# First stage (norm and QKV projection): an early square-root activation on the scalar engine, and a new place for the Q/K transposes in the tensor engine's order

A Trainium2 kernel in raw Bass, reviewed for correctness before it was run.

## The reference

~~~python
import jax, jax.numpy as jnp
from jax import lax
import numpy as np
D_MODEL = 1024
BATCH = 1
SEQ = 512
DEPTH = 1
DEC_BATCH = 1
DEC_SEQ = 1024
PAST_LEN = 128
GRID_W = 64
N_Q_HEADS = 8
N_KV_HEADS = 2
GQA_GROUP = N_Q_HEADS // N_KV_HEADS
HEAD_DIM = 64
ATTN_WIDTH = N_Q_HEADS * HEAD_DIM
KV_WIDTH = N_KV_HEADS * HEAD_DIM
ROPE_THETA = 10000.0
Q_BLOCK = 128
M_HEADS = 4
M_HEAD_DIM = 128
M_WIDTH = M_HEADS * M_HEAD_DIM
M_CHUNK = 64
N_GATE_PRE = 4 * M_HEADS
D_FF = 2816
CONV_W = 3
EPS = 1e-6
IN_SIZES = (ATTN_WIDTH, KV_WIDTH, KV_WIDTH,
            M_WIDTH, M_WIDTH, M_WIDTH, M_WIDTH,
            N_GATE_PRE,
            D_MODEL, D_MODEL)
D_IN = ATTN_WIDTH + 2 * KV_WIDTH + 4 * M_WIDTH + N_GATE_PRE + 2 * D_MODEL
kernel_name = "hybrid_axial_gqa_mlstm_convffn_encoder"
def rmsnorm(x, g):
    xf = x.astype(jnp.float32)
    y = xf * lax.rsqrt(jnp.mean(xf * xf, axis=-1, keepdims=True) + EPS) * g.astype(jnp.float32)
    return y.astype(x.dtype)
def axial_angles(S):
    rows = S // GRID_W
    r = jnp.repeat(jnp.arange(rows, dtype=jnp.float32), GRID_W)
    c = jnp.tile(jnp.arange(GRID_W, dtype=jnp.float32), rows)
    n_pairs_axis = HEAD_DIM // 4
    freq = ROPE_THETA ** (-jnp.arange(n_pairs_axis, dtype=jnp.float32) / n_pairs_axis)
    ang = jnp.concatenate([r[:, None] * freq, c[:, None] * freq], axis=-1)
    return jnp.cos(ang), jnp.sin(ang)
def apply_rope(x, cos, sin):
    B, S, H, dh = x.shape
    xf = x.astype(jnp.float32).reshape(B, S, H, dh // 2, 2)
    x0, x1 = xf[..., 0], xf[..., 1]
    c, s = cos[None, :, None, :], sin[None, :, None, :]
    out = jnp.stack([x0 * c - x1 * s, x0 * s + x1 * c], axis=-1)
    return out.reshape(B, S, H, dh).astype(x.dtype)
def axial_gqa(q, k, v, q_norm, k_norm):
    B, S, _ = q.shape
    q = rmsnorm(q.reshape(B, S, N_Q_HEADS, HEAD_DIM), q_norm)
    k = rmsnorm(k.reshape(B, S, N_KV_HEADS, HEAD_DIM), k_norm)
    v = v.reshape(B, S, N_KV_HEADS, HEAD_DIM)
    cos, sin = axial_angles(S)
    q = apply_rope(q, cos, sin)
    k = apply_rope(k, cos, sin)
    q = q.reshape(B, S, N_KV_HEADS, GQA_GROUP, HEAD_DIM).transpose(0, 2, 3, 1, 4) * (HEAD_DIM ** -0.5)
    k = k.transpose(0, 2, 1, 3)
    v = v.transpose(0, 2, 1, 3)
    nb = S // Q_BLOCK
    qb = q.reshape(B, N_KV_HEADS, GQA_GROUP, nb, Q_BLOCK, HEAD_DIM).transpose(3, 0, 1, 2, 4, 5)
    def block(qblk):
        s = jnp.einsum('bkgqd,bksd->bkgqs', qblk, k).astype(jnp.float32)
        p = jax.nn.softmax(s, axis=-1).astype(v.dtype)
        return jnp.einsum('bkgqs,bksd->bkgqd', p, v)
    o = lax.map(block, qb)
    return o.transpose(1, 0, 4, 2, 3, 5).reshape(B, S, ATTN_WIDTH)
def mlstm_scan(q, k, v, li, lf):
    B, H, S, dk = q.shape
    dv = v.shape[-1]
    L = M_CHUNK
    N = S // L
    def chunks(a):
        return jnp.moveaxis(a.reshape((B, H, N, L) + a.shape[3:]), 2, 0)
    tri = jnp.tril(jnp.ones((L, L), dtype=bool))
    def step(carry, inp):
        C, n, m = carry
        qc, kc, vc, ic, fc = inp
        b = jnp.cumsum(fc, axis=-1)
        Dm = jnp.where(tri, b[..., :, None] - b[..., None, :] + ic[..., None, :], -jnp.inf)
        inter = b + m[..., None]
        mt = jnp.maximum(jnp.max(Dm, axis=-1), inter)
        W = jnp.exp(Dm - mt[..., None]) * jnp.einsum('bhtd,bhsd->bhts', qc, kc)
        dec = jnp.exp(inter - mt)
        num = jnp.einsum('bhts,bhse->bhte', W, vc) + dec[..., None] * jnp.einsum('bhtd,bhde->bhte', qc, C)
        den = jnp.sum(W, axis=-1) + dec * jnp.einsum('bhtd,bhd->bht', qc, n)
        h = num / jnp.maximum(jnp.abs(den), jnp.exp(-mt))[..., None]
        bL = b[..., -1]
        ws = bL[..., None] - b + ic
        m_new = jnp.maximum(bL + m, jnp.max(ws, axis=-1))
        a = jnp.exp(bL + m - m_new)
        w = jnp.exp(ws - m_new[..., None])
        C = a[..., None, None] * C + jnp.einsum('bhs,bhsd,bhse->bhde', w, kc, vc)
        n = a[..., None] * n + jnp.einsum('bhs,bhsd->bhd', w, kc)
        return (C, n, m_new), h
    init = (jnp.zeros((B, H, dk, dv), jnp.float32), jnp.zeros((B, H, dk), jnp.float32),
            jnp.zeros((B, H), jnp.float32))
    _, hs = lax.scan(step, init, (chunks(q), chunks(k), chunks(v), chunks(li), chunks(lf)))
    return jnp.moveaxis(hs, 0, 2).reshape(B, H, S, dv)
def bidir_mlstm(q, k, v, o, gate_pre, b_if, mlstm_norm):
    B, S, _ = q.shape
    def heads(a):
        return a.astype(jnp.float32).reshape(B, S, M_HEADS, M_HEAD_DIM).transpose(0, 2, 1, 3)
    qh, kh, vh = heads(q), heads(k) * (M_HEAD_DIM ** -0.5), heads(v)
    g = (gate_pre.astype(jnp.float32) + b_if.astype(jnp.float32)).reshape(B, S, 4, M_HEADS)
    g = g.transpose(2, 0, 3, 1)
    i_f, lf_f = g[0], jax.nn.log_sigmoid(g[1])
    i_b, lf_b = g[2], jax.nn.log_sigmoid(g[3])
    h_f = mlstm_scan(qh, kh, vh, i_f, lf_f)
    flip = lambda a: jnp.flip(a, axis=2)
    h_b = flip(mlstm_scan(flip(qh), flip(kh), flip(vh), flip(i_b), flip(lf_b)))
    h = (h_f + h_b).transpose(0, 2, 1, 3)
    h = rmsnorm(h, mlstm_norm.reshape(M_HEADS, M_HEAD_DIM)).reshape(B, S, M_WIDTH)
    return (h * jax.nn.sigmoid(o.astype(jnp.float32))).astype(q.dtype)
def dwconv_centred(g, w, b):
    S = g.shape[1]
    gp = jnp.pad(g, ((0, 0), (CONV_W // 2, CONV_W // 2), (0, 0)))
    out = gp[:, 0:S] * w[0]
    for j in range(1, CONV_W):
        out = out + gp[:, j:j + S] * w[j]
    return out + b
def block_layer(x, norm_mix_pre, w_in, b_if, q_norm, k_norm, mlstm_norm, w_attn_o, w_mlstm_o,
                w_out, norm_mix_post, norm_ffn_pre, w_up, conv_w, conv_b, w_down, norm_ffn_post):
    h = rmsnorm(x, norm_mix_pre)
    z = h @ w_in
    idx = [int(i) for i in np.cumsum(IN_SIZES)[:-1]]
    aq, ak, av, mq, mk, mv, mo, gate_pre, ga, gm = jnp.split(z, idx, axis=-1)
    a_out = axial_gqa(aq, ak, av, q_norm, k_norm) @ w_attn_o
    m_out = bidir_mlstm(mq, mk, mv, mo, gate_pre, b_if, mlstm_norm) @ w_mlstm_o
    merged = jax.nn.sigmoid(ga) * a_out + jax.nn.sigmoid(gm) * m_out
    x = x + rmsnorm(merged @ w_out, norm_mix_post)
    h = rmsnorm(x, norm_ffn_pre)
    u = h @ w_up
    gate, val = u[..., :D_FF], u[..., D_FF:]
    gate = dwconv_centred(gate, conv_w, conv_b)
    y = (jax.nn.gelu(gate, approximate=True) * val) @ w_down
    return x + rmsnorm(y, norm_ffn_post)
def setup_inputs(seed: int = 0) -> dict:
    key = jax.random.key(seed)
    ks = jax.random.split(key, 24)
    f32 = jnp.float32
    def w(k, shape, fan_in):
        return jax.random.normal(k, shape, f32) * (fan_in ** -0.5)
    def gain(k, shape):
        return 1.0 + 0.05 * jax.random.normal(k, shape, f32)
    kb = jax.random.split(ks[17], 4)
    fbias = jnp.linspace(3.0, 6.0, M_HEADS, dtype=f32)
    b_if = jnp.concatenate([
        0.1 * jax.random.normal(kb[0], (M_HEADS,), f32),
        fbias + 0.1 * jax.random.normal(kb[1], (M_HEADS,), f32),
        0.1 * jax.random.normal(kb[2], (M_HEADS,), f32),
        fbias + 0.1 * jax.random.normal(kb[3], (M_HEADS,), f32)])
    b_if = jnp.tile(b_if[None], (DEPTH, 1))
    return {
        "x_prompt": jax.random.normal(ks[0], (BATCH, SEQ, D_MODEL), f32),
        "x_sample": jax.random.normal(ks[1], (DEC_BATCH, DEC_SEQ, D_MODEL), f32),
        "norm_mix_pre": gain(ks[2], (DEPTH, D_MODEL)),
        "w_in": w(ks[3], (DEPTH, D_MODEL, D_IN), D_MODEL),
        "b_if": b_if,
        "q_norm": gain(ks[4], (DEPTH, HEAD_DIM)),
        "k_norm": gain(ks[5], (DEPTH, HEAD_DIM)),
        "mlstm_norm": gain(ks[6], (DEPTH, M_WIDTH)),
        "w_attn_o": w(ks[7], (DEPTH, ATTN_WIDTH, D_MODEL), ATTN_WIDTH),
        "w_mlstm_o": w(ks[8], (DEPTH, M_WIDTH, D_MODEL), M_WIDTH),
        "w_out": w(ks[9], (DEPTH, D_MODEL, D_MODEL), D_MODEL),
        "norm_mix_post": gain(ks[10], (DEPTH, D_MODEL)),
        "norm_ffn_pre": gain(ks[11], (DEPTH, D_MODEL)),
        "w_up": w(ks[12], (DEPTH, D_MODEL, 2 * D_FF), D_MODEL),
        "conv_w": w(ks[13], (DEPTH, CONV_W, D_FF), CONV_W),
        "conv_b": 0.01 * jax.random.normal(ks[14], (DEPTH, D_FF), f32),
        "w_down": w(ks[15], (DEPTH, D_FF, D_MODEL), D_FF),
        "norm_ffn_post": gain(ks[16], (DEPTH, D_MODEL)),
    }
def reference(x_prompt, x_sample, norm_mix_pre, w_in, b_if, q_norm, k_norm, mlstm_norm,
              w_attn_o, w_mlstm_o, w_out, norm_mix_post, norm_ffn_pre, w_up, conv_w, conv_b,
              w_down, norm_ffn_post):
    def trunk(x):
        for l in range(DEPTH):
            x = block_layer(x, norm_mix_pre[l], w_in[l], b_if[l], q_norm[l], k_norm[l],
                            mlstm_norm[l], w_attn_o[l], w_mlstm_o[l], w_out[l], norm_mix_post[l],
                            norm_ffn_pre[l], w_up[l], conv_w[l], conv_b[l], w_down[l],
                            norm_ffn_post[l])
        return x
    y_prompt = trunk(x_prompt)
    y_sample = trunk(x_sample)
    return (y_prompt, y_sample)
_drawn_inputs = setup_inputs
def setup_inputs(seed=0):
    import zlib
    import numpy as np
    out = dict(_drawn_inputs(seed))
    spreads = {}
    factors = {'q_norm': 8.0, 'k_norm': 8.0, 'conv_b': 8.0, 'mlstm_norm': 2.683}
    for name, (base, spread) in spreads.items():
        noise = np.random.default_rng([zlib.crc32(name.encode()), seed]).standard_normal(out[name].shape)
        drawn = base * np.exp(spread * noise) if base else spread * noise
        out[name] = __import__('jax').numpy.asarray(drawn.astype(out[name].dtype))
    for name, factor in factors.items():
        out[name] = (out[name] * factor).astype(out[name].dtype)
    return out
~~~

## The kernel before

This version passed the check below.

Parts that the change does not touch are left out, as marked.

~~~python
from contextlib import ExitStack
import concourse.bass as bass
from concourse import mybir
F32 = mybir.dt.float32
F32R = mybir.dt.float32r
ACT = mybir.ActivationFunctionType
ALU = mybir.AluOpType
AX_X = mybir.AxisListType.X
P = 128
D = 1024
KD = D // P
SEG_TILES = (4, 8)
NT = sum(SEG_TILES)
TOK = NT * P
CH = 512
NCH = TOK // CH
GRID_W = 64
HEAD = 64
NQ, NKV = 8, 2
QK = (NQ + NKV) * HEAD
QKV = QK + NKV * HEAD
NHEADS_QK = NQ + NKV
MH, MD = 4, 128
MW = MH * MD
FF = 2816
NFF = FF // P
CONV_W = 3
EPS = 1e-6
COL_M = QKV
COL_O = COL_M + 3 * MW
COL_GATE = COL_O + MW
N_GATE = 4 * MH
COL_GA = COL_GATE + N_GATE
Q_SCALE = HEAD ** -0.5
NEG = -1.0e30
SEG_OF_CHUNK = [(0, 4), (4, 12), (4, 12)]
A_GROUPS = 4
# ... lines 38 to 46 left out
def norm_and_qkv(nc, k):
    with ExitStack() as ctx:
        def sb(name, shape, dt=F32):
            return ctx.enter_context(nc.sbuf_tensor(name, shape, dt))
        used = []
        def sem(name):
            used.append(ctx.enter_context(nc.semaphore(name)))
            return used[-1]
        fill = k.fill
        WQ = QKV + N_GATE
# ... lines 57 to 70 left out
        g_pad = sb("gate_cols", [P, 2, P])
        qk_n = sb("qk_n", [P, NHEADS_QK, HEAD])
        rot_a = sb("rot_a", [P, NHEADS_QK, HEAD // 2])
        rot_b = sb("rot_b", [P, NHEADS_QK, HEAD // 2])
        qk_r = sb("qk_r", [P, NHEADS_QK, HEAD])
        qkT_hi, qkT_lo = (sb(f"qkT_{s}", [P, 2, QK // P, P], F32R) for s in ("hi", "lo"))
        stat = sb("stat", [P, 8])
        qstat = sb("qstat", [P, 4, NHEADS_QK])
        pT2 = ctx.enter_context(nc.psum_tensor("pT", [P, 2, CH], F32))
        pT = pT2[:, :, :].rearrange("p b (a t) -> p (b a) t", t=P)
        fill.pZ = pT2
        pQ = ctx.enter_context(nc.psum_tensor("pQ", [P, 2, D], F32))
        pR = ctx.enter_context(nc.psum_tensor("pR", [P, KD, P], F32))
        gain_in, const_in = sem("mix_gain_in"), sem("const_in")
        w_in = [sem(f"qkv_w_in{b}") for b in range(4)]
        w_hi_done, w_split = sem("qkv_w_hi_done"), sem("qkv_w_split")
        x_in = [sem(f"x_in{b}") for b in range(2)]
        squared, rooted, rs_ready = sem("squared"), sem("rooted"), sem("rs_ready")
        x_scaled, x_turned = sem("x_scaled_s"), sem("x_turned")
        h_hi_done, h_lo_done = sem("h_hi_done"), sem("h_lo_done")
        h_out, v_out, qkT_out = ([sem(f"{n}{b}") for b in range(2)] for n in ("h_out", "v_out", "qkT_out"))
        qkv_done, qk_squared, qk_summed = sem("qkv_done"), sem("qk_squared"), sem("qk_summed")
        qk_rooted, qk_rs, qk_normed = sem("qk_rooted"), sem("qk_rs"), sem("qk_normed")
        v_copied, v_split, gates_placed = sem("v_copied"), sem("v_split_a"), sem("gates_placed")
        qk_gained, half_a, qk_rot = sem("qk_gained"), sem("half_a"), sem("qk_rot")
        qk_turned, qkT_copied, qkT_split = sem("qk_turned"), sem("qkT_copied"), sem("qkT_split")
        gates_kept, gates_zero = sem("gates_kept"), sem("gates_zero")
        rot_free, gain_scaled = sem("rot_free"), sem("q_gain_scaled")
        block = ctx.enter_context(nc.Block())
        wv = k.w_in.rearrange("(t p) n -> t p n", p=P)
        tile_of_h = [x.rearrange("(a p) t -> p a t", p=P) for x in (k.h_hi, k.h_lo)]
        tile_of_qk = [x.rearrange("(a p) t -> p a t", p=P) for x in (k.qk_hi, k.qk_lo)]
        def cols(t):
            return slice(t * P, (t + 1) * P)
        def h_tile(t):
            if t < CH // P:
                return fill.h_hi[:, 0:KD, cols(t)], fill.h_lo[:, 0:KD, cols(t)]
            return h_hi[t % 2][:, :, :], h_lo[t % 2][:, :, :]
        @block.sync
        def _(sp):
            def load_x(t):
                if t >= 2:
                    sp.wait_ge(x_scaled, t - 1)
                    sp.wait_ge(squared, t - 1)
                sp.dma_start(x_t[:, t % 2, :], k.x[cols(t), :]).then_inc(x_in[t % 2], 16)
            def load_w(kt):
                if kt >= 4:
                    sp.wait_ge(w_split, kt - 3)
                sp.dma_start(raw[:, kt % 4, 0:QKV], wv[kt, :, 0:QKV]).then_inc(w_in[kt % 4], 16)
                sp.dma_start(raw[:, kt % 4, QKV:WQ], wv[kt, :, COL_GATE:COL_GATE + N_GATE]).then_inc(w_in[kt % 4], 16)
            def store_h(t):
                sp.wait_ge(h_lo_done, t + 1)
                sp.dma_start(tile_of_h[0][:, :, cols(t)], h_tile(t)[0].bitcast(F32)).then_inc(h_out[t % 2], 16)
                sp.dma_start(tile_of_h[1][:, :, cols(t)], h_tile(t)[1].bitcast(F32)).then_inc(h_out[t % 2], 16)
            def store_v(t):
# ... lines 126 to 165 left out
        def _(act):
            def statistics(t):
# ... lines 168 to 171 left out
                act.activation(xs[:, b, :], x_t[:, b, :], ACT.Square,
                               accum_out=stat[:, b:b + 1]).then_inc(squared, 1)
                act.wait_ge(squared, t + 1)
                act.activation(stat[:, 2 + b:3 + b], stat[:, b:b + 1], ACT.Sqrt, scale=1.0 / D,
                               bias=k.eps[:, 0:1]).then_inc(rooted, 1)
            def keep_hi(t):
# ... lines 178 to 182 left out
            def qk_stats(t):
                b = t % 2
                act.wait_ge(qkv_done, t + 1)
                if t:
                    act.wait_ge(qk_summed, t)
                act.activation(qk_sq[:, :, :].rearrange("p h d -> p (h d)"), pQ[:, b, 0:QK],
                               ACT.Square).then_inc(qk_squared, 1)
                if t >= 2:
                    act.wait_ge(v_out[b], 32 * (t // 2))
                act.activation(v_hi[:, b, :], pQ[:, b, QK:QKV], ACT.Copy).then_inc(v_copied, 1)
                if t >= 2:
                    act.wait_ge(qk_turned, t - 1)
                else:
                    act.wait_ge(gates_zero, 1)
                act.activation(g_pad[:, b, :].rearrange("p (a d n) -> p d a n", a=2, d=2)[:, :, :, 0:MH],
                               pQ[:, b, QKV:WQ].rearrange("p (d a n) -> p d a n", d=2, a=2),
                               ACT.Copy).then_inc(gates_placed, 1)
                act.wait_ge(qk_summed, t + 1)
                act.activation(qstat[:, 1, :], qstat[:, 0, :], ACT.Sqrt, scale=1.0 / HEAD,
                               bias=k.eps[:, 0:1]).then_inc(qk_rooted, 1)
            def keep_qkT(t):
                act.wait_ge(qk_turned, t + 1)
                if t >= 2:
                    act.wait_ge(qkT_out[t % 2], 32 * (t // 2))
                act.activation(qkT_hi[:, t % 2, :, :], pR[:, 0:QK // P, :], ACT.Copy).then_inc(qkT_copied, 1)
                act.activation(k.gates[:, cols(t)], pR[:, QK // P, :], ACT.Copy).then_inc(gates_kept, 1)
            def w_high(kt):
                act.wait_ge(w_in[kt % 4], 32 * (kt // 4 + 1))
                act.activation(wq_hi[:, kt, :], raw[:, kt % 4, :], ACT.Copy).then_inc(w_hi_done, 1)
            act.dma_start(gain[:, :], k.norm_mix_pre.partition_broadcast(P)).then_inc(gain_in, 16)
            statistics(0)
            w_high(0)
            statistics(1)
            w_high(1)
            keep_hi(0)
            w_high(2)
            w_high(3)
            keep_hi(1)
            for kt in range(4, KD):
                w_high(kt)
            statistics(2)
            for t in range(NT):
                if t + 2 < NT:
                    keep_hi(t + 2)
                qk_stats(t)
                if t + 3 < NT:
                    statistics(t + 3)
                if t:
                    keep_qkT(t - 1)
                if t in (6, 8):
                    fill.high(act, (t - 6) // 2)
            fill.keep(act, 0)
            fill.high(act, 2)
            keep_qkT(NT - 1)
            for g in range(1, A_GROUPS):
                fill.keep(act, g)
                fill.high(act, g + 2)
        @block.vector
        def _(dve):
# ... lines 242 to 245 left out
            def scale(t):
                b = t % 2
                dve.wait_ge(rooted, t + 1)
                dve.reciprocal(stat[:, 4 + b:5 + b], stat[:, 2 + b:3 + b]).then_inc(rs_ready, 1)
                dve.wait_ge(rs_ready, t + 1)
                if t >= 2:
                    dve.wait_ge(x_turned, t - 1)
                dve.scalar_tensor_tensor(out=xs[:, b, :], in0=x_t[:, b, :], scalar=stat[:, 4 + b:5 + b],
                                         in1=gain[:, :], op0=ALU.mult, op1=ALU.mult).then_inc(x_scaled, 1)
            def keep_lo(t):
# ... lines 256 to 295 left out
            for h0, h1, g, factor in ((0, NQ, 0, Q_SCALE), (NQ, NHEADS_QK, 1, 1.0)):
                dve.tensor_scalar(qk_gain[:, h0:h1, :], head_gain[:, g:g + 1, :].to_broadcast([P, h1 - h0, HEAD]),
                                  factor, None, ALU.mult).then_inc(gain_scaled, 1)
            dve.wait_ge(gain_scaled, 2)
            for t in range(NT):
# ... lines 301 to 320 left out
                c_row, s_row = (a[:, t:t + 1, :].to_broadcast([P, NHEADS_QK, HEAD // 2]) for a in (cos, sin))
                pool.wait_ge(qk_gained, t + 1)
                if t:
                    pool.wait_ge(qk_rot, 2 * t)
                pool.tensor_tensor(rot_a[:, :, :], x0, c_row, ALU.mult).then_inc(half_a, 1)
                pool.tensor_tensor(rot_b[:, :, :], x1, s_row, ALU.mult).then_inc(half_a, 1)
                pool.wait_ge(half_a, 3 * t + 2)
                if t:
                    pool.wait_ge(qk_turned, t)
                pool.tensor_tensor(turned[:, :, :, 0], rot_a[:, :, :], rot_b[:, :, :],
                                   ALU.subtract).then_inc(qk_rot, 1)
                pool.wait_ge(qk_rot, 2 * t + 1)
                pool.tensor_tensor(rot_a[:, :, :], x0, s_row, ALU.mult).then_inc(half_a, 1)
                pool.tensor_tensor(rot_b[:, :, :], x1, c_row, ALU.mult).then_inc(rot_free, 1)
                pool.wait_ge(half_a, 3 * t + 3)
                pool.wait_ge(rot_free, t + 1)
                pool.tensor_tensor(turned[:, :, :, 1], rot_a[:, :, :], rot_b[:, :, :],
                                   ALU.add).then_inc(qk_rot, 1)
        @block.tensor
        def _(pe):
            def turn_x(t):
                pe.wait_ge(x_scaled, t + 1)
                if t:
                    pe.wait_ge(h_lo_done, t)
                for kt in range(KD):
                    last = pe.transpose(pT[:, kt, :], xs[:, t % 2, kt * P:(kt + 1) * P], k.ident[:, :])
                last.then_inc(x_turned, 1)
            def project(t):
                b = t % 2
                pe.wait_ge(h_lo_done, t + 1)
                if t >= 2:
                    pe.wait_ge(qk_normed, t - 1)
                    pe.wait_ge(v_split, t - 1)
                    pe.wait_ge(gates_placed, t - 1)
                for c0, c1 in ((0, CH), (CH, WQ)):
                    for kt in range(KD):
                        if not t:
                            pe.wait_ge(w_split, kt + 1)
                        last = mm3(pe, pQ[:, b, c0:c1], h_tile(t)[0][:, kt, :], h_tile(t)[1][:, kt, :],
                                   wq_hi[:, kt, c0:c1], wq_lo[:, kt, c0:c1], kt == 0, kt == KD - 1)
                last.then_inc(qkv_done, 1)
            def turn_qk(t):
                pe.wait_ge(qk_rot, 2 * t + 2)
                pe.wait_ge(gates_placed, t + 1)
                if t:
                    pe.wait_ge(qkT_split, t)
                    pe.wait_ge(gates_kept, t)
                for a in range(QK // P):
                    pe.transpose(pR[:, a, :], qk_r[:, 2 * a:2 * a + 2, :].rearrange("p h d -> p (h d)"),
                                 k.ident[:, :])
                pe.transpose(pR[:, QK // P, :], g_pad[:, t % 2, :], k.ident[:, :]).then_inc(qk_turned, 1)
            turn_x(0)
            turn_x(1)
            project(0)
            for t in range(NT):
                if t + 2 < NT:
                    turn_x(t + 2)
                if t == NT - 1:
                    fill.run(pe, KD)
                if t:
                    turn_qk(t - 1)
                if t + 1 < NT:
                    project(t + 1)
            fill.run(pe, 2 * KD)
            turn_qk(NT - 1)
            fill.run(pe, KD * A_GROUPS - fill.begun)
    return used
def units_by_slot(n, slots, front=0):
    out = [(i + 1) * (n - front) // slots - i * (n - front) // slots for i in range(slots)]
    out[0] += front
    return out
class Projection:
    RAW, OUT, SLOTS, PASS = 2, 4, 10, 16
    def __init__(self, nc, ctx, k):
        def sb(name, shape, dt=F32):
            return ctx.enter_context(nc.sbuf_tensor(name, shape, dt))
        def sem(name):
            return ctx.enter_context(nc.semaphore(name))
        self.k, self.slots, self.pZ, self.begun, self.asked = k, self.SLOTS, None, 0, self.KEPT
        self.groups = 2 * NCH * self.PASS
        self.raw = sb("win_raw", [P, 2, KD, P])
        self.w_hi, self.w_lo = sb("win_hi", [P, 2, KD, P], F32R), sb("win_lo", [P, 2, KD, P], F32R)
        self.h_hi, self.h_lo = sb("hT_hi", [P, self.slots, CH], F32R), sb("hT_lo", [P, self.slots, CH], F32R)
        self.z_st = sb("z_st", [P, self.OUT, CH])
        self.w_in, self.z_out = [sem(f"win_in{b}") for b in range(2)], [sem(f"z_out{b}") for b in range(self.OUT)]
        self.h_in = [sem(f"hT_in{b}") for b in range(self.slots)]
        self.hi_done, self.split = sem("win_hi_done"), sem("win_split")
        self.product, self.kept, self.h_free = sem("z_product"), sem("z_kept"), sem("hT_free")
    KEPT = KD
    def ends(self, start, units):
# ... lines 411 to 430 left out
    def load_h(self, sp, j):
        cc, kt = divmod(j, KD)
        c, s = cc % NCH, j % self.slots
        if j >= self.slots:
            c0, kt0 = divmod(j - self.slots, KD)
            if kt0 == KD - 1:
                sp.wait_ge(self.product, (c0 + 1) * self.PASS)
            else:
                sp.wait_ge(self.h_free, (KD - 1) * c0 + kt0 + 1)
        for x, dst in ((self.k.h_hi, self.h_hi), (self.k.h_lo, self.h_lo)):
            sp.dma_start(dst[:, s, :].bitcast(F32), x[kt * P:(kt + 1) * P, c * CH:(c + 1) * CH]).then_inc(self.h_in[s], 16)
    def load_ready(self, sp, done):
        while self.asked < 2 * NCH * KD and (self.asked < self.slots or self.frees(self.asked) < done):
            self.load_h(sp, self.asked)
            self.asked += 1
# ... lines 446 to 472 left out
    def unit(self, pe, x):
# ... lines 474 to 477 left out
        if kt == 0:
            pe.wait_ge(self.split, g + 1)
            if g >= 2:
                pe.wait_ge(self.kept, g - 1)
        if i == 0 and j >= self.KEPT:
            pe.wait_ge(self.h_in[s], 32 * (j // self.slots + (0 if s < self.KEPT else 1)))
        done = mm3(pe, self.pZ[:, b, :], self.w_hi[:, b, kt, :], self.w_lo[:, b, kt, :],
# ... lines 485 to 493 left out
def attention(nc, k):
    with ExitStack() as ctx:
        def sb(name, shape, dt=F32):
            return ctx.enter_context(nc.sbuf_tensor(name, shape, dt))
        used = []
        def sem(name):
            used.append(ctx.enter_context(nc.semaphore(name)))
# ... lines 501 to 503 left out
        fill.pZ = ctx.enter_context(nc.psum_tensor("pZ_a", [P, 2, CH], F32))
        UNITS = [(g, c, NQ // NKV * g + j) for g in range(NKV) for c in range(NCH) for j in range(NQ // NKV)]
        KT = [SEG_OF_CHUNK[c][1] - SEG_OF_CHUNK[c][0] for _, c, _ in UNITS]
        STEPS = [(u, s) for u in range(len(UNITS)) for s in range(KT[u] // 2)]
        NU, NS = len(UNITS), len(STEPS)
        FIRST = [STEPS.index((u, 0)) for u in range(NU)] + [NS]
        LEAD = 4
        PIECES = [[] for _ in range(NS + LEAD)]
        BEGUN = [0]
# ... lines 513 to 518 left out
        START, LAST_PART = KD * A_GROUPS, (4, 6, 6)
        DUE = units_by_slot(fill.groups // 2 * KD - START, NS + LEAD, front=6)
        ENDS = fill.ends(START, DUE + [sum(LAST_PART)])
# ... lines 522 to 532 left out
        R = 64
# ... lines 534 to 537 left out
        pS = ctx.enter_context(nc.psum_tensor("pS", [P, 2, CH], F32))
        pM = ctx.enter_context(nc.psum_tensor("pM", [P, 2, CH], F32))
        pD = ctx.enter_context(nc.psum_tensor("pDen", [P, CH], F32))
        pO = ctx.enter_context(nc.psum_tensor("pO", [P, CH], F32))
# ... lines 542 to 568 left out
        M_ORDER = []
# ... lines 570 to 572 left out
        M_AT = {x: m for m, x in enumerate(M_ORDER)}
# ... lines 574 to 581 left out
        SCANS_FROM = 10
# ... lines 583 to 585 left out
        def _(sp):
# ... lines 587 to 621 left out
            for i in slots():
                for u in starting(i + 2):
                    if u >= 1 and u + 2 < NU:
                        load_q(u + 2)
                if i == seg1:
# ... lines 627 to 674 left out
        def _(act):
# ... lines 676 to 696 left out
            def gate_parts(n):
# ... lines 698 to 708 left out
                elif n == 4:
                    act.wait_ge(g_act, 4)
                    act.activation(t0[:, :], t1[:, :], ACT.Ln, bias=k.one[0:R, 0:1]).then_inc(g_act, 1)
            for i in slots():
                if i + 1 >= 0 and i + 1 < NS:
                    exp(i + 1)
                if i + 1 >= 0 and i + 1 < NS:
                    keep_hi(i + 1)
                for u in starting(i + 3):
# ... lines 718 to 735 left out
        def _(dve):
            def reduce(u, p):
# ... lines 738 to 741 left out
                if n == 1:
                    if u and p == 0:
                        dve.wait_ge(m_turned, u)
                    dve.tensor_reduce(tops[:, qb, H2:H2 + 1], pM[:, piece_bank(at), :], AX_X, ALU.max).then_inc(reduced, 1)
# ... lines 746 to 787 left out
            def scan(out_t, data1, op1, n):
# ... lines 789 to 792 left out
                else:
                    rev = slice(s1 - 1, s0 - 1 if s0 else None, -1)
                    dve.tensor_tensor_scan(out_t[32:64, rev], g_ones[32:64, 0:s1 - s0], data1[32:64, rev], 0.0,
                                           ALU.mult, op1).then_inc(g_dve, 1)
            def gate_scans(n):
# ... lines 798 to 810 left out
                elif n == 10:
                    dve.wait_ge(g_dve, 10)
                    dve.tensor_scalar(gf[:, :], t0[:, :], -1.0, None, ALU.mult).then_inc(g_dve, 1)
                elif n == 11:
                    dve.wait_ge(g_dve, 11)
# ... lines 816 to 821 left out
            for i in slots():
                if i + 1 >= 0 and i + 1 < NS:
                    keep_lo(i + 1)
                for u in ending(i - 2):
# ... lines 826 to 836 left out
                for u in ending(i):
                    add_halves(u)
                if i >= SCANS_FROM and (i - SCANS_FROM) % 2 == 0:
                    gate_scans((i - SCANS_FROM) // 2)
            for g in ended_before(NS):
# ... lines 842 to 854 left out
        def _(pe):
            def project(n):
                fill.run(pe, n)
            def piece(u, p):
# ... lines 859 to 886 left out
            def weigh(i):
# ... lines 888 to 894 left out
                for a, kt in enumerate(keys(u, step)):
                    cols = slice(a * CH, (a + 1) * CH)
                    pe.matmul(pO[:, :], v_both[:, kt, :], p_hi[:, i % 3, cols], start=step == 0 and a == 0, stop=False)
                    last = pe.matmul(pO[:, :], v_both[:, kt, :], p_lo[:, i % 3, cols], start=False,
                                     stop=2 * step + a == KT[u] - 1)
# ... lines 900 to 920 left out
            for i in slots():
                due = DUE[i + LEAD]
                project(due - 2 * (due // 3))
                if i == -LEAD:
                    pe.wait_ge(fixed, 2)
# ... lines 926 to 928 left out
                if i >= 0:
                    weigh(i)
                project(due // 3)
                if i + 2 >= 0 and i + 2 < NS:
                    scores(i + 2)
                for u in ending(i - 1):
# ... lines 935 to 938 left out
                for u, p in PIECES[i + LEAD][:half_done]:
                    piece(u, p)
                project(due // 3)
                for u, p in PIECES[i + LEAD][half_done:]:
                    piece(u, p)
            project(LAST_PART[0])
            sums(NU - 1)
            project(LAST_PART[1])
            turn_inverse(NU - 1)
            project(LAST_PART[2])
            pe.wait_ge(exped, 2 * NS)
            pe.wait_ge(g_dve, 12)
# ... lines 951 to 953 left out
def mlstm(nc, k):
    with ExitStack() as ctx:
        def sb(name, shape, dt=F32):
            return ctx.enter_context(nc.sbuf_tensor(name, shape, dt))
        used = []
        def sem(name):
            used.append(ctx.enter_context(nc.semaphore(name)))
            return used[-1]
        fill = k.fill
        fill.pZ = ctx.enter_context(nc.psum_tensor("pZ_m", [P, 2, CH], F32))
        RING, MRING = 3, 4
# ... lines 965 to 984 left out
        pS = ctx.enter_context(nc.psum_tensor("pMS", [P, 2, CH], F32))
        pN = ctx.enter_context(nc.psum_tensor("pMN", [P, 2, CH], F32))
        pV = ctx.enter_context(nc.psum_tensor("pMV", [P, 2, 4, MD], F32))
# ... lines 988 to 1002 left out
        STEPS = [(c, i) for c in range(NCH) for i in range(*SEG_OF_CHUNK[c])]
        ONE = []
        for s, (c, i) in enumerate(STEPS):
            r = i - 4 * c
            if r <= 3:
                ONE.append((s, 0, max(r, 0), 4, r if r >= 0 else None))
            if r >= 0:
                ONE.append((s, 1, 0, min(r, 3) + 1, r if r <= 3 else None))
        NS, NI = len(STEPS), len(ONE)
        LAST = [max(m for m, x in enumerate(ONE) if STEPS[x[0]][0] == c) for c in range(NCH)]
        ITEMS = [(n, m) for n in range(MH) for m in range(NI)]
        FIRST = [n * NI + min(m for m, x in enumerate(ONE) if x[0] == s) for n in range(MH) for s in range(NS)]
        DIAG = [x for x, (n, m) in enumerate(ITEMS) if ONE[m][4] is not None]
        PREPARE = {3: 1, 6: 2, 16: 0}
        SUMS, DENOMINATOR, TURN, DIVIDE = 1, 2, 3, 4
        SQUARES, ROOT, NORM, NORM_TURN, GATE = 5, 6, 7, 7, 9
        TAIL = GATE
        FIRST_WAY = {}
        for x, (n, m) in enumerate(ITEMS):
            FIRST_WAY.setdefault((NCH * n + STEPS[ONE[m][0]][0], ONE[m][1]), x)
        START = fill.begun
        SLOTS = len(ITEMS) + TAIL
        DUE = units_by_slot(fill.groups * KD - START - 2 * TAIL, len(ITEMS), front=10) + [2] * TAIL
        ENDS = fill.ends(START, DUE)
# ... lines 1027 to 1093 left out
        def _(pool):
# ... lines 1095 to 1129 left out
            for x in range(SLOTS):
                while asked < len(DIAG) and DIAG[asked] <= x + 2:
                    mask(asked)
                    asked += 1
                if x < len(ITEMS):
                    add_up(x)
                for j in after(x, ROOT):
                    pool.wait_ge(squared, 4 * (j + 1))
                    if j:
                        pool.wait_ge(n_scaled, j)
                    pool.tensor_scalar(ss[:, :], ss[:, :], MD * EPS, None, ALU.add).then_inc(guarded, 1)
                    pool.wait_ge(guarded, j + 1)
                    pool.tensor_tensor(rs[:, :], ss[:, :], power[:, :], ALU.pow).then_inc(rooted, 1)
# ... lines 1143 to 1145 left out
        def _(act):
# ... lines 1147 to 1156 left out
            def decays(x):
# ... lines 1158 to 1165 left out
                if x == first_of(chunk(x)):
                    act.wait_ge(neg_in[c], 32 * (n + 1))
                if diag is not None:
                    y = DIAG.index(x)
                    act.wait_ge(masked, y + 1)
                    last = act.activation(w_all[:, x % RING, diag * P:(diag + 1) * P], negA_m[:, y % MRING, :],
                                          ACT.Exp, bias=bias)
                for lo, hi in ((b0, b1),) if diag is None else ((b0, diag), (diag + 1, b1)):
                    if lo < hi:
                        last = act.activation(w_all[:, x % RING, lo * P:hi * P],
# ... lines 1176 to 1214 left out
        def _(dve):
            def prepare(j):
# ... lines 1217 to 1220 left out
                tiles = slice(4 * c, 4 * c + 4)
                dve.tensor_scalar(a_head[:, :, tiles], k.a_col[:, :, tiles, n], 1.0, None, ALU.mult).then_inc(a_ready, 1)
                dve.wait_ge(hi_qk, 2 * (j + 1))
                dve.scalar_tensor_tensor(out=k_lo[:, cut(c)], in0=raw[:, b, 1, :], scalar=MD ** -0.5,
# ... lines 1225 to 1297 left out
            dve.wait_ge(gain_in, 16 * MH)
            dve.tensor_scalar(half_gain[:, :], gain[:, :], 0.5 * MD ** 0.5, None, ALU.mult).then_inc(gain_half, 1)
            for x in range(SLOTS):
                if x + 1 < len(ITEMS):
# ... lines 1302 to 1322 left out
        def _(pe):
            def project(n):
                fill.run(pe, n)
            def prepare(j):
# ... lines 1327 to 1345 left out
            def weigh(x):
# ... lines 1347 to 1352 left out
                first = x == FIRST_WAY[j, d]
                if first and j:
                    pe.wait_ge(copied_b if d else copied_f, j)
                cols = slice(b0 * P, b1 * P)
# ... lines 1357 to 1388 left out
            for x in range(len(ITEMS)):
                for j in made_ready(x):
                    ready_at[j] = x
            project(DUE[0] - 6)
            prepare(0)
            project(6)
            pe.wait_ge(fixed, 2)
            scores(0)
            scores(1)
            for x in range(SLOTS):
# ... lines 1399 to 1401 left out
                if x >= len(ITEMS):
                    project(due)
                else:
                    for j in made_ready(x):
                        prepare(j)
                    project(due - due // 2)
                    n, m = ITEMS[x]
                    t = NS * n + ONE[m][0]
                    if FIRST[t] == x and t + 2 < NS * MH:
                        scores(t + 2)
                    weigh(x)
                    project(due // 2)
                for j in after(x, SUMS):
                    denominators(j)
# ... lines 1416 to 1418 left out
def late_half(nc, k):
    with ExitStack() as ctx:
        def sem(name):
            return ctx.enter_context(nc.semaphore(name))
        X_hi, X_lo = k.b_hi, k.b_lo
        KB = MW // P
        def allocate(stack):
            def sb(name, shape, dt=F32):
                return stack.enter_context(nc.sbuf_tensor(name, shape, dt))
            return sb
        with ExitStack() as first:
# ... lines 1430 to 1443 left out
            post, pre = sb("post_gain", [P, D]), sb("pre_gain", [P, D])
            stat = sb("o_stat", [P, 8])
            ffn_raw = sb("ffn_raw", [P, 2, D])
            g_hi, g_lo = sb("wg_hi", [P, KD, P], F32R), sb("wg_lo", [P, KD, P], F32R)
# ... lines 1448 to 1453 left out
        GP = TOK + 4
# ... lines 1455 to 1459 left out
        with ExitStack() as banks:
            pY = banks.enter_context(nc.psum_tensor("pY", [P, 2, D], F32))
            with ExitStack() as only_merge:
                pB = only_merge.enter_context(nc.psum_tensor("pB", [P, 2, 2, CH], F32))
            pT = banks.enter_context(nc.psum_tensor("pHT", [P, KD, P], F32))
            pN = banks.enter_context(nc.psum_tensor("pNormed", [P, D], F32))
        pG = ctx.enter_context(nc.psum_tensor("pG", [P, NCH, CH], F32))
        pV = ctx.enter_context(nc.psum_tensor("pVal", [P, NCH, CH], F32))
        pD = ctx.enter_context(nc.psum_tensor("pD", [P, 2, CH], F32))
# ... lines 1469 to 1483 left out
        XR = 4
# ... lines 1485 to 1493 left out
        HALVES = [(h, kt) for h in range(D // CH) for kt in range(KD)]
        WO_AT = {f: (2 * (f - 1), 2 * (f - 1) + 1) for f in range(1, 5)}
        MERGED = NCH * KD
        PAD_AT = [1, 3 + CH, 3 + 2 * CH]
        NEEDS = [1, 3, 3]
        NDT = NT * (D // CH)
# ... lines 1500 to 1515 left out
        def _(sp):
# ... lines 1517 to 1580 left out
            def load(at, b, src, first=False):
                if not first:
                    sp.wait_ge(s.wsplit, at)
                sp.dma_start(ffn_raw[:, b, :] if src is None else src[0](ffn_raw[:, b, :]), src[1]).then_inc(s.raw_in[b], 16)
            def gate_value(f, odd, first=False):
                at = 3 * f
# ... lines 1587 to 1639 left out
        def _(act):
# ... lines 1641 to 1646 left out
            def post_root(t):
# ... lines 1648 to 1650 left out
                else:
                    act.wait_ge(mixed, 2 * MERGED)
                act.activation(pN[:, :], pY[:, t % 2, :], ACT.Square, accum_out=stat[:, 0:1]).then_inc(a_stat, 1)
                act.wait_ge(a_stat, 4 * t + 1)
                act.activation(stat[:, 1:2], stat[:, 0:1], ACT.Sqrt, scale=1.0 / D, bias=k.eps[:, 0:1]).then_inc(a_stat, 1)
            def pre_root(t):
                act.wait_ge(x1_done, t + 1)
                act.dma_start(k.x1[cols(t), :], x_t[:, t % 2, :]).then_inc(x1_out[t % 2], 16)
                act.activation(pN[:, :], x_t[:, t % 2, :], ACT.Square, accum_out=stat[:, 3:4]).then_inc(a_stat, 1)
                act.wait_ge(a_stat, 4 * t + 3)
                act.activation(stat[:, 4:5], stat[:, 3:4], ACT.Sqrt, scale=1.0 / D, bias=k.eps[:, 0:1]).then_inc(a_stat, 1)
            def keep_hi(t):
                act.wait_ge(turned, t + 1)
# ... lines 1664 to 1691 left out
            def gelus(f):
                for c in range(NCH):
                    at = NCH * f + c
                    wait_apart(act, k, s.conv_s, 3 * at + 3 + 1)
                    wait_apart(act, k, s.act_l, at + 1)
                    b = conv_b[:, bass.ds(f, 1)] if not isinstance(f, int) else conv_b[:, f:f + 1]
                    act.activation(gelu[:, :], conv[:, :], ACT.Gelu_apprx_tanh, bias=b).then_inc(s.gelu_done, 1)
                    act.wait_ge(s.act_f32, at + 2)
# ... lines 1700 to 1705 left out
            for t in range(NT):
# ... lines 1707 to 1710 left out
                act.wait_ge(squared, t + 1)
                act.activation(f_stat[:, 1, t:t + 1], f_stat[:, 0, t:t + 1], ACT.Sqrt, scale=1.0 / D,
                               bias=k.eps[:, 0:1]).then_inc(rooted, 1)
        @block.vector
        def _(dve):
# ... lines 1716 to 1752 left out
            def post_norm(t):
                dve.wait_ge(a_stat, 4 * t + 2)
                dve.reciprocal(stat[:, 2:3], stat[:, 1:2]).then_inc(v_rs, 1)
                dve.wait_ge(v_rs, 2 * t + 1)
                dve.scalar_tensor_tensor(out=pN[:, :], in0=pY[:, t % 2, :], scalar=stat[:, 2:3], in1=post[:, :],
                                         op0=ALU.mult, op1=ALU.mult).then_inc(normed, 1)
                dve.wait_ge(normed, t + 1)
                dve.wait_ge(x_in[t % 2], 16 * (t // 2 + 1))
                dve.tensor_tensor(x_t[:, t % 2, :], x_t[:, t % 2, :], pN[:, :], ALU.add).then_inc(x1_done, 1)
                dve.wait_ge(a_stat, 4 * t + 4)
                dve.reciprocal(stat[:, 5:6], stat[:, 4:5]).then_inc(v_rs, 1)
                dve.wait_ge(v_rs, 2 * t + 2)
                if t:
                    dve.wait_ge(turned, t)
                dve.scalar_tensor_tensor(out=row[:, :], in0=x_t[:, t % 2, :], scalar=stat[:, 5:6], in1=pre[:, :],
                                         op0=ALU.mult, op1=ALU.mult).then_inc(h_scaled, 1)
            def keep_lo(t):
# ... lines 1770 to 1830 left out
            def activate(f):
                for c in range(NCH):
# ... lines 1833 to 1836 left out
                    def tap(w):
                        return taps[:, w, bass.ds(f, 1)] if not isinstance(f, int) else taps[:, w, f:f + 1]
                    dve.tensor_scalar(conv[:, :], gate[:, a - 1:a - 1 + CH], tap(0), None, ALU.mult).then_inc(s.conv_s, 1)
                    for w in (1, 2):
                        dve.wait_ge(s.conv_s, 3 * at + w + 1)
# ... lines 1842 to 1999 left out
class Loops:
    def __init__(self, ctx, nc):
        def sem(name):
            return ctx.enter_context(nc.semaphore(name))
# ... lines 2004 to 2021 left out
def constants(nc, k):
    made = k.made
    with nc.Block() as block:
        @block.gpsimd
        def _(pool):
            pool.memset(k.eps[:, :], EPS).then_inc(made, 1)
            pool.memset(k.one[:, :], 1.0).then_inc(made, 1)
            pool.memset(k.ident[:, :], 0.0).then_inc(made, 1)
            pool.memset(k.mask[:, :, :], 0.0).then_inc(made, 1)
# ... lines 2031 to 2038 left out
def encoder_block(nc, x, norm_mix_pre, w_in, b_if, q_norm, k_norm, mlstm_norm_w, w_attn_o, w_mlstm_o, w_out,
# ... lines 2040 to 2045 left out
    def scratch(name, shape, dt=F32):
        return nc.dram_tensor(name, shape, dt).ap()
# ... lines 2048 to 2054 left out
    with ExitStack() as ctx:
        def sb(stack, name, shape, dt=F32):
            return stack.enter_context(nc.sbuf_tensor(name, shape, dt))
        k.ident, k.mask = sb(ctx, "ident", [P, P]), sb(ctx, "mask", [P, 2, P])
        k.eps, k.one = sb(ctx, "eps", [P, 1]), sb(ctx, "one", [P, 1])
        k.made = ctx.enter_context(nc.semaphore("constants_made"))
        k.waits_apart = ctx.enter_context(nc.semaphore("waits_apart"))
# ... lines 2062 to 2083 left out
_WEIGHTS = ["norm_mix_pre", "w_in", "b_if", "q_norm", "k_norm", "mlstm_norm", "w_attn_o", "w_mlstm_o", "w_out",
            "norm_mix_post", "norm_ffn_pre", "w_up", "conv_w", "conv_b", "w_down", "norm_ffn_post"]
def kernel(**inputs):
# ... lines 2087 to 2098 left out
    args = [nc.dram_tensor(n, a.shape, mybir.dt.from_np(a.dtype), kind="ExternalInput").ap()
            for n, a in arrays.items()]
    args.append(nc.dram_tensor("out_y", (TOK, D), F32, kind="ExternalOutput").ap())
# ... lines 2102 to 2106 left out
~~~

## The change

The change aims to shorten the first stage. A one-column `ACT.Sqrt` on a constant at the head of the scalar queue brings in the activation table while the first token tile is still being loaded. On the tensor engine, `turn_qk(t - 1)` moves between the two column halves of `project(t + 1)`. The rotation of tile t-1 on the pool engine then has the first half's matmuls to hide behind, instead of stalling the tensor queue.

~~~diff
--- before.py
+++ after.py
@@ -94,8 +94,9 @@
         v_copied, v_split, gates_placed = sem("v_copied"), sem("v_split_a"), sem("gates_placed")
         qk_gained, half_a, qk_rot = sem("qk_gained"), sem("half_a"), sem("qk_rot")
         qk_turned, qkT_copied, qkT_split = sem("qk_turned"), sem("qkT_copied"), sem("qkT_split")
         gates_kept, gates_zero = sem("gates_kept"), sem("gates_zero")
+        table_there = sem("root_table_there")
         rot_free, gain_scaled = sem("rot_free"), sem("q_gain_scaled")
         block = ctx.enter_context(nc.Block())
         wv = k.w_in.rearrange("(t p) n -> t p n", p=P)
         tile_of_h = [x.rearrange("(a p) t -> p a t", p=P) for x in (k.h_hi, k.h_lo)]
@@ -209,8 +210,10 @@
             def w_high(kt):
                 act.wait_ge(w_in[kt % 4], 32 * (kt // 4 + 1))
                 act.activation(wq_hi[:, kt, :], raw[:, kt % 4, :], ACT.Copy).then_inc(w_hi_done, 1)
             act.dma_start(gain[:, :], k.norm_mix_pre.partition_broadcast(P)).then_inc(gain_in, 16)
+            act.activation(stat[:, 6:7], k.one[:, 0:1], ACT.Sqrt).then_inc(table_there, 1)
+            act.wait_ge(table_there, 1)
             statistics(0)
             w_high(0)
             statistics(1)
             w_high(1)
@@ -344,16 +347,18 @@
                     pe.wait_ge(h_lo_done, t)
                 for kt in range(KD):
                     last = pe.transpose(pT[:, kt, :], xs[:, t % 2, kt * P:(kt + 1) * P], k.ident[:, :])
                 last.then_inc(x_turned, 1)
-            def project(t):
+            def project(t, between=None):
                 b = t % 2
                 pe.wait_ge(h_lo_done, t + 1)
                 if t >= 2:
                     pe.wait_ge(qk_normed, t - 1)
                     pe.wait_ge(v_split, t - 1)
                     pe.wait_ge(gates_placed, t - 1)
                 for c0, c1 in ((0, CH), (CH, WQ)):
+                    if c0 and between is not None:
+                        turn_qk(between)
                     for kt in range(KD):
                         if not t:
                             pe.wait_ge(w_split, kt + 1)
                         last = mm3(pe, pQ[:, b, c0:c1], h_tile(t)[0][:, kt, :], h_tile(t)[1][:, kt, :],
@@ -374,14 +379,13 @@
             project(0)
             for t in range(NT):
                 if t + 2 < NT:
                     turn_x(t + 2)
-                if t == NT - 1:
+                if t + 1 < NT:
+                    project(t + 1, t - 1 if t else None)
+                else:
                     fill.run(pe, KD)
-                if t:
                     turn_qk(t - 1)
-                if t + 1 < NT:
-                    project(t + 1)
             fill.run(pe, 2 * KD)
             turn_qk(NT - 1)
             fill.run(pe, KD * A_GROUPS - fill.begun)
     return used
~~~

## The check

The check is the build for the chip, then a run in the instruction-level simulator with its race detector on. The run must end, and the outputs must be finite and agree with the reference within bounds. The ways it can end:

A. it passes
B. a data race: two accesses to the same memory (SBUF, PSUM or DRAM) that nothing orders, a PSUM bank conflict among them
C. a semaphore race: a wait that different increments can meet, or an increment or clear that is not ordered with a wait and can change what the wait sees
D. deadlock or hang: instructions wait on each other for ever, whether the build finds the cycle, the simulator stops, or the run times out
E. NaN or inf turns up in an output or on the way
F. wrong values: finite, but they differ from the reference by more than the check allows
G. a read of memory that was never written or still holds another tile's data, or an access out of bounds
H. the build refuses the kernel: no space, an operand or instruction that the hardware rules do not allow, or a check of the builder such as low-precision accumulation
I. the chip stops the program with an error

## The review, before the run

**1. The early Sqrt reads `k.one`.** `act.activation(stat[:, 6:7], k.one[:, 0:1], ACT.Sqrt)` runs before any visible wait on the scalar queue. The pool engine writes `k.one` in `constants`, in an earlier `nc.Block()`. The read is safe if the end of that block joins the engines.
- The rest of the kernel depends on the same ordering. `turn_x(0)` reads `k.ident` after waiting only for `x_scaled`, and `statistics` reads `k.eps` with no wait on `made` in the lines shown.
- Stages also reuse SBUF and PSUM from one block to the next.
- If the end of that block did not join the engines and a wait on `made` sat in the four hidden lines of `statistics`, the new read would come before it and be a race. This place deserves the least trust.

**2. The destination.** `stat` is `[P, 8]`, and the visible uses are columns b, 2+b and 4+b, so 0 to 5. Column 6 has no visible reader or other writer. `table_there` gets one increment and one wait for 1, and `sem()` puts it in `used` like the others. Sqrt of 1.0 is finite. The default bias is already used by the Square activations.

**3. Tensor order and deadlock.** In trip t the old order was `turn_x(t+2)`, `turn_qk(t-1)`, `project(t+1)`. The new order is `turn_x(t+2)`, first half, `turn_qk(t-1)`, second half. The new risk is that a wait at the head of `project(t+1)` needs `qk_turned` = t.
- `h_lo_done` ≥ t+2 is already demanded by `turn_x(t+2)` while that exists. For t = 10 it concerns tile 11, whose transposes ran at t = 9.
- `qk_normed` ≥ t concerns tile t-1. `turn_qk(t-1)` itself needs it through `qk_gained` and `qk_rot` 2t, so it cannot depend on that transpose.
- `gates_placed` ≥ t is a direct wait of `turn_qk(t-1)`. On the scalar side it needs `qk_turned` ≥ t-2, which came in trip t-2.
- `v_split` ≥ t is the vector engine's split of tile t-1. It would be circular only if that split followed the split of Q/K tile t-1, which needs `keep_qkT(t-1)`. The vector loop body is hidden, but the scalar loop runs `keep_qkT(t - 1)` one trip after `qk_stats(t-1)`, so a matching vector order is safe.

`keep_qkT(t-1)` waits for `qk_turned` ≥ t, now met in mid-projection. `qk_stats(t+1)` waits for `qkv_done` ≥ t+2, which comes later on the tensor queue. The scalar program has these two in the same order.

**4. Counts.** Trip 0 passes `None`. Trips 1 to 10 transpose tiles 0 to 9, and `between is not None` handles tile 0. Trip 11 runs `fill.run(pe, KD)` and then `turn_qk(10)`, as before, and tile 11 follows the next fill. That makes twelve `qk_turned` and twelve `qkv_done` increments.

**5. PSUM.** `pQ[:, b, :]` spans two banks. WQ = 784, so columns 0:512 fill one bank and 512:784 lie in the other. The first accumulation group ends at `kt == KD - 1` before the transposes start, and these write `pR`, a separate tensor. No group is open across them.
- `pQ` reuse is still guarded explicitly by `qk_normed`, `v_split` and `gates_placed`.
- `pR` reuse is still guarded by `qkT_split` and `gates_kept`.

**6. Other buffers.**
- `qk_r` is rewritten by the pool engine only after `pool.wait_ge(qk_turned, t)`.
- `g_pad[b]` is rewritten after `qk_turned` ≥ t-1.
- The h tile of t+1 is read until the second half ends, and `qkv_done` is incremented only there. `x_turned` for tile t+3 also comes after it on the same queue.
- The fill's use of `pT2` still follows `project(11)`, which waits for `h_lo_done` ≥ 12.

**7. Numerics and build.** Operands, shapes and accumulation order are unchanged. `last` in `project` is local, so the nested call does not disturb it. One more semaphore stays within the limit on the counts visible in this stage.

Chances: A 89%, B 4%, C 1%, D 3%, E 0.5%, F 1%, G 0.5%, H 0.5%, I 0.5%.

Forecast: A.

## The result

The version passed the check. It also gave the right result on a Trainium2 chip.

## Which parts matter

Each of these was run through the same check:

- the change without its part at lines 213 to 213 (from `statistics(0)`) of the kernel before: passed the check

## Why

**What the tensor queue changes.** In trip t the old order was `turn_x(t + 2)`, `turn_qk(t - 1)`, `project(t + 1)`. The new order places `turn_qk(t - 1)` between the two halves of `project(t + 1)`. The increments leave the queue in the same order as before: `x_turned`, then `qk_turned`, then `qkv_done`, because `last.then_inc(qkv_done, 1)` still follows both halves. The new constraint is that the head waits and the first half of `project(t + 1)` now precede the transposes of tile t-1.

**Deadlock, waiter and holder in code order.** The waits at the head of `project(t + 1)` stand first, and `qk_turned` = t is published behind them.
- A hang needs a head wait that depends on that publication. The waits are `h_lo_done` ≥ t+2 and, from t = 1, `qk_normed`, `v_split` and `gates_placed` ≥ t.
- `gates_placed` = t comes from `qk_stats(t-1)`. Its own wait is `qk_turned` ≥ t-2, which `turn_qk(t-3)` publishes in tensor trip t-2.
- The scalar queue reaches `keep_qkT(t - 1)`, its first wait for `qk_turned` = t, one trip after `qk_stats(t-1)`.
- `h_lo_done` ≥ t+2 was already demanded by `turn_x(t+2)` up to t = 9. For t = 10 the wait is new in front of `turn_qk(9)`.
- The vector loop that posts `qk_normed`, `v_split` and `h_lo_done` is not printed in full. The passing run shows that no cycle goes through it.

**PSUM reuse.** Trip t writes `pQ[:, b, :]` for tile t+1, which is tile t-1's slot. Before, `pe.wait_ge(qk_rot, 2 * t + 2)` inside `turn_qk(t - 1)`, there `qk_rot` ≥ 2t, also stood ahead of that write. Now `qk_normed` carries it for the first half, whose columns 0:512 hold only Q, and the run with the race detector on found no race. By the semaphore names the scalar engine's Q/K square leads to `qk_normed` through `qk_summed` and `qk_rooted`; the vector lines are not printed. The V copy and the gate copy read columns 640:784, which the second half writes; `v_split` and `gates_placed` cover them. Had `qk_normed` been dropped as covered by the transposes, the first half could have overwritten tile t-1 while it was still being read, unless the unprinted vector order makes another wait cover it. This was not run.

**Accumulation groups.** A slot of `pQ` is 4 KiB per partition, two banks. Columns 0:512 fill one bank and 512:784 lie in the other. The first group is closed by `kt == KD - 1` before the transposes, which write `pR`, a separate tensor. The Trainium skill's page "PSUM — Partial Sum Buffer" confines what a first matmul clears to its own bank, so no partial sum is disturbed.

**Counts.** Trips 1 to 10 transpose tiles 0 to 9. Trip 11 does tile 10, and the tail does tile 11, so twelve in all. The test `between is not None` matters: a plain `if between` would skip tile 0, and the pool engine, which waits for `qk_turned` ≥ 1 in its tile 1, would never post the `qk_rot` ≥ 4 that `turn_qk(1)` waits for. Without `c0 and`, `turn_qk` would be called twice for each of tiles 0 to 9. Neither was run.

**The early Sqrt.** It reads `k.one` and writes column 6 of `stat`, whose other visible uses stop at column 5. `table_there` has one increment and one wait. The version without this part passed, and so did the full one with the race detector on. The Sqrt is therefore not needed for correctness and disturbs nothing the check sees.

**Not settled.** The lines that order `k.one` against `constants` are not all printed. No run shown measures time, so neither the hidden table load nor the shorter tensor stall is demonstrated.

## On a chip

This version gave the right result on a Trainium2 chip, so for that run nothing about correctness is left open by the simulator pass. By the Trainium skill's page "PSUM — Partial Sum Buffer", the hardware does not stall colliding bank accesses, so the explicit waits on `pQ` and `pR` must hold under any timing; one right result does not prove every timing. Nothing shown settles the speed.

## The review in hindsight

The forecast of A was right. The deciding step was section 3. It named the new deadlock risk, a head wait of `project(t+1)` that needs `qk_turned` = t, and took the four waits one by one. For `gates_placed` it counted back to `qk_turned` ≥ t-2, published in trip t-2.

Section 5 closed the second hazard by noting that `pQ` reuse is still guarded explicitly. Section 4 checked that tile 0 survives `between is not None`.

Two points stayed conditional: the vector engine's order behind `v_split`, and the ordering of `k.one`. Both depend partly on lines not printed, and the review said what each would need in order to fail. It called `k.one` the place of least trust. The version passed with and without the early Sqrt, so that doubt came to nothing.

## What to carry to other kernels

When work is moved inside another routine on an in-order queue, list the waits that now come before it and trace each back to make sure none needs the moved work's own increment. Then look for protection that the old position gave by accident, such as a wait that also guarded a buffer's reuse, and confirm that explicit waits cover it. Check that the conditions on the moved call run it once per tile, tile 0 included, and that no accumulation group is open in a bank it writes.
